# A change to a kernel

A Trainium2 kernel in raw Bass. Each change is traced through the code before it is run; then its result is given, and at the end why.

## The inputs

From the reference program:

~~~python
D_MODEL = 1024
BATCH = 1
SEQ = 512
DEPTH = 1
HEAD_DIM = 64
A_Q_HEADS = 6
A_KV_HEADS = 2
A_GROUPS = A_Q_HEADS // A_KV_HEADS
B_Q_HEADS = 6
B_KV_HEADS = 2
B_GROUPS = B_Q_HEADS // B_KV_HEADS
M_HEADS = 4
N_MEM = 256
GRID_W = 64
Q_BLOCK = 128
WINDOW = 128
ROPE_THETA = 10000.0
N_BRANCHES = 3
N_EXPERTS = 32
TOP_K = 4
D_EXPERT = D_MODEL
SWIGLU_ALPHA = 1.702
SWIGLU_LIMIT = 7.0
MOE_BLOCK = 128
EPS = 1e-6
A_Q = A_Q_HEADS * HEAD_DIM
A_KV = A_KV_HEADS * HEAD_DIM
B_Q = B_Q_HEADS * HEAD_DIM
B_KV = B_KV_HEADS * HEAD_DIM
M_Q = M_HEADS * HEAD_DIM
GATE_W = N_BRANCHES * D_MODEL
IN_WIDTH = A_Q + 2 * A_KV + B_Q + 2 * B_KV + M_Q + GATE_W
kernel_name = "hybrid_gated_gqa_window_memory_moe_encoder"
_drawn_inputs = setup_inputs
def setup_inputs(seed: int = 0) -> dict:
    key = jax.random.key(seed)
    ks = jax.random.split(key, 24)
    f32 = jnp.float32
    w = lambda k, shape, fan_in: jax.random.normal(k, shape, f32) * fan_in ** -0.5
    gain = lambda k, shape: 1.0 + 0.02 * jax.random.normal(k, shape, f32)
    small = lambda k, shape, sc: sc * jax.random.normal(k, shape, f32)
    L = DEPTH
    return {
        "x": jax.random.normal(ks[0], (BATCH, SEQ, D_MODEL), f32),
        "mem": jax.random.normal(ks[1], (BATCH, N_MEM, D_MODEL), f32),
        "norm_mix": gain(ks[2], (L, D_MODEL)),
        "w_in": w(ks[3], (L, D_MODEL, IN_WIDTH), D_MODEL),
        "q_norm_a": gain(ks[4], (L, HEAD_DIM)),
        "k_norm_a": gain(ks[5], (L, HEAD_DIM)),
        "sink_b": small(ks[6], (L, B_Q_HEADS), 0.5),
        "norm_mem": gain(ks[7], (L, D_MODEL)),
        "w_mem_kv": w(ks[8], (L, D_MODEL, 2 * M_Q), D_MODEL),
        "w_branch_a": w(ks[9], (L, A_Q, D_MODEL), A_Q),
        "w_branch_b": w(ks[10], (L, B_Q, D_MODEL), B_Q),
        "w_branch_m": w(ks[11], (L, M_Q, D_MODEL), M_Q),
        "w_out": w(ks[12], (L, D_MODEL, D_MODEL), D_MODEL),
        "norm_ffn": gain(ks[13], (L, D_MODEL)),
        "w_router": w(ks[14], (L, D_MODEL, N_EXPERTS), D_MODEL),
        "b_router": small(ks[15], (L, N_EXPERTS), 0.01),
        "w_gate_up": w(ks[16], (L, N_EXPERTS, D_MODEL, 2 * D_EXPERT), D_MODEL),
        "b_gate_up": small(ks[17], (L, N_EXPERTS, 2 * D_EXPERT), 0.02),
        "w_down": w(ks[18], (L, N_EXPERTS, D_EXPERT, D_MODEL), D_EXPERT),
        "b_down": small(ks[19], (L, N_EXPERTS, D_MODEL), 0.02),
        "norm_final": gain(ks[20], (D_MODEL,)),
    }
def setup_inputs(seed=0):
    import zlib
    import numpy as np
    out = dict(_drawn_inputs(seed))
    spreads = {}
    factors = {'norm_mix': 3.018,
     'q_norm_a': 6.422,
     'k_norm_a': 7.023,
     'sink_b': 61.576,
     'norm_mem': 5.471,
     'b_gate_up': 18.361,
     'b_down': 21.312,
     'norm_final': 8.678,
     'norm_ffn': 4.428,
     'b_router': 6.634}
    for name, (base, spread) in spreads.items():
        noise = np.random.default_rng([zlib.crc32(name.encode()), seed]).standard_normal(out[name].shape)
        drawn = base * np.exp(spread * noise) if base else spread * noise
        out[name] = __import__('jax').numpy.asarray(drawn.astype(out[name].dtype))
    for name, factor in factors.items():
        out[name] = (out[name] * factor).astype(out[name].dtype)
    return out
~~~

## The kernel

This version passes the check below. Parts that the changes do not touch are left out, as marked.

~~~python
from contextlib import ExitStack
import numpy as np
import concourse.bass as bass
from concourse import mybir
ALU = mybir.AluOpType
ACT = mybir.ActivationFunctionType
AX_X = mybir.AxisListType.X
F32 = mybir.dt.float32
F32R = mybir.dt.float32r
BF16 = mybir.dt.bfloat16
I32 = mybir.dt.int32
U32 = mybir.dt.uint32
P = 128
D = 1024
SEQ = 512
TB = SEQ // P
KD = D // P
N_MEM = 256
MB = N_MEM // P
HD = 64
N_Q = 6
GROUPS = 3
M_HEADS = 4
GRID_W = 64
EPS = 1e-6
SCALE = HD ** -0.5
MASKED = -1e30
N_EXP = 32
TOP_K = 4
ALPHA = 1.702
LIMIT = 7.0
SLOTS = 128
MAX_JOBS = (SEQ * TOP_K + N_EXP * (SLOTS - 1)) // SLOTS + 1
NJ = MAX_JOBS + MAX_JOBS % 2 + 1
QA, KA, VA = 0, 384, 512
QB, KB, VB = 640, 1024, 1152
QM, GATES = 1280, 1536
COLS = 512
UNIT = KD * COLS
W_ROPE = 4 * TB * HD
CONST_W = 3 * P + 8 + 2 * P
def constants():
# ... lines 43 to 51 left out
    rope = np.stack([np.concatenate([row_c, col_c], 1), np.concatenate([row_s, col_s], 1), full_c, full_s])
    rope = rope.reshape(4, TB, P, HD).transpose(2, 0, 1, 3).reshape(P, W_ROPE)
# ... lines 54 to 61 left out
    before = (p[:, None] < p[None, :]).astype(np.float32)
# ... lines 63 to 67 left out
class Tally:
    def __init__(self, eng, sem, start=0):
        self.eng, self.sem, self.n = eng, sem, start
    def inc(self, ins):
        ins.then_inc(self.sem, 1)
        self.n += 1
    def link(self, ins):
        self.inc(ins)
        self.eng.wait_ge(self.sem, self.n)
def encoder_kernel(nc, x, mem, norm_mix, w_in, q_norm_a, k_norm_a, sink_b, norm_mem, w_mem_kv,
# ... lines 78 to 80 left out
    with ctx:
        KIB = 1024
        base = -(-nc.sbuf_base // 32) * 32
        ctx.enter_context(nc.sbuf_tensor("whole_sbuf", [P, (nc.sbuf_usable_end - base - 64) // 4], F32))
        def sb(name, shape, dt, at):
            return nc.alloc_sbuf_tensor_at(name, shape, dt, offset=base + at)
        def sem(name):
            return ctx.enter_context(nc.semaphore(name))
        wh = [sb(f"w_high{i}", [P, UNIT], F32R, at) for i, at in enumerate((0, 16 * KIB, 128 * KIB))]
        wl = [sb(f"w_low{i}", [P, UNIT], F32R, at) for i, at in enumerate((32 * KIB, 48 * KIB, 144 * KIB))]
        raw = [sb(f"w_raw{i}", [P, UNIT], F32, (64 + 16 * i) * KIB) for i in range(4)]
        x_sb = sb("x_sb", [P, TB, D], F32, 96 * KIB)
        mem_sb = sb("mem_sb", [P, MB, D], F32, 112 * KIB)
        mix_gain = sb("mix_gain", [P, D], F32, 120 * KIB)
        mem_gain = sb("mem_gain", [P, D], F32, 124 * KIB)
        proj = sb("proj", [P, TB, GATES], F32, 96 * KIB)
        squares = sb("squares", [P, TB, COLS], F32, 120 * KIB)
        probs = sb("probs", [P, TB, COLS], F32, 120 * KIB)
# ... lines 99 to 102 left out
        mem_hi = sb("mem_hi", [P, KD, N_MEM], F32R, 160 * KIB)
        mem_lo = sb("mem_lo", [P, KD, N_MEM], F32R, 168 * KIB)
        y_t = sb("y_t", [P, KD, SEQ], F32, 160 * KIB)
        kv_mem = sb("kv_mem", [P, MB, COLS], F32, 166 * KIB)
        merged = sb("merged", [P, TB, D], F32, 160 * KIB)
        h2 = sb("h2", [P, TB, D], F32, 160 * KIB)
        bias_f = sb("bias_f", [96, 3 * D], F32, 176 * KIB)
        q_t = sb("q_t", [P, N_Q, SEQ], F32, 176 * KIB)
        k_t = sb("k_t", [P, SEQ], F32, 188 * KIB)
        probs_t = sb("probs_t", [P, TB, SEQ], F32, 190 * KIB)
        rope_sb = sb("rope_sb", [P, 4, TB, HD], F32, 190 * KIB)
        rope_cos = sb("rope_cos", [P, 512], F32, 194 * KIB)
        rope_sin = sb("rope_sin", [P, 512], F32, 196 * KIB)
        head_gain = sb("head_gain", [P, 8, HD], F32, 188 * KIB)
        gate_sb = sb("gate_sb", [P, TB, COLS], F32, 176 * KIB)
        gated = sb("gated", [P, 2, COLS], F32, 184 * KIB)
        x2 = sb("x2", [P, TB, D], F32, 176 * KIB)
        ffn_gain = sb("ffn_gain", [P, D], F32, 192 * KIB)
        at = 198 * KIB
        def small(name, shape, dt):
            nonlocal at
            t = sb(name, shape, dt, at)
            size = int(np.prod(shape[1:])) * (2 if dt == BF16 else 4)
            at += -(-size // 32) * 32
            return t
        band = small("band", [P, 3, P], BF16)
        sinks = small("sinks", [P, N_Q], F32)
        sinks8 = small("sinks8", [P, N_Q, TB], F32)
        row_ss = small("row_ss", [P, 8], F32)
        row_ms = small("row_ms", [P, 8], F32)
        row_rt = small("row_rt", [P, 8], F32)
        row_rstd = small("row_rstd", [P, 8], F32)
        head_ss = small("head_ss", [P, 32], F32)
        head_rt = small("head_rt", [P, 32], F32)
        head_max = small("head_max", [P, 2, TB], F32)
        neg_max = small("neg_max", [P, 2, TB], F32)
        row_sum = small("row_sum", [P, 2, TB], F32)
        sink_exp = small("sink_exp", [P, 2, TB], F32)
        row_inv = small("row_inv", [P, 2, TB], F32)
# ... lines 142 to 147 left out
        ident_b = sb("ident_b", [P, P], BF16, 206 * KIB + 1056)
# ... lines 149 to 153 left out
        before = small("before", [P, P], F32)
# ... lines 155 to 206 left out
        ps = ctx.enter_context(nc.psum_tensor("ps", [P, 8, 512], F32))
        h2_rows = nc.dram_tensor("h2_rows", (SEQ + SLOTS, D), F32).ap()
        x_rows = nc.dram_tensor("x_rows", (SEQ + SLOTS, D), F32).ap()
        x_in = [sem(f"x_in{t}") for t in range(TB)]
        mem_in = sem("mem_in")
        const_in = sem("const_in")
        gains_in = sem("gains_in")
        rope_in = sem("rope_in")
        band_in = sem("band_in")
        bias_in = sem("bias_in")
        raw_in = [sem(f"raw_in{i}") for i in range(2)]
        part_in = [sem(f"part_in{i}") for i in range(8)]
        x2_in = sem("x2_in")
        router_in = sem("router_in")
        ones_ready = sem("ones_ready")
        pool_chain = sem("pool_chain")
        dve_chain = sem("dve_chain")
# ... lines 224 to 233 left out
        gemm_ps = sem("gemm_ps")
        proj_done = sem("proj_done")
        rope_done = sem("rope_done")
# ... lines 237 to 239 left out
        qk_low = sem("qk_low")
        qk_high = sem("qk_high")
        score_ps = sem("score_ps")
        max_ready = sem("max_ready")
        exp_done = sem("exp_done")
        sink_done = sem("sink_done")
        probs_ready = sem("probs_ready")
        pt_ps = sem("pt_ps")
        pt_done = sem("pt_done")
# ... lines 249 to 313 left out
        def heads_split(dst, src, nk):
            parts = []
            for g in range(2):
                for j in range(GROUPS):
                    parts.append((dst[:, :, (2 * j + g) * HD:(2 * j + g + 1) * HD],
                                  src[:, :, (GROUPS * g + j) * HD:(GROUPS * g + j + 1) * HD]))
            return parts
        def unit_parts(u):
            r = kview(raw[u % 2], KD, COLS)
            if u == 0:
                return heads_split(r[:, :, 0:384], w_in_k[:, :, QA:KA], KD) + [(r[:, :, 384:512], w_in_k[:, :, KA:VA])]
            if u == 1:
                return [(r[:, :, 0:128], w_in_k[:, :, VA:QB])] + heads_split(r[:, :, 128:512], w_in_k[:, :, QB:KB], KD)
            if u == 2:
                return [(r, w_in_k[:, :, KB:GATES])]
# ... lines 329 to 332 left out
            half, branch = (u - 4) // 2 // 3, (u - 4) // 2 % 3
            if u % 2 == 0:
                c = GATES + branch * D + half * COLS
                return [(r, w_in_k[:, :, c:c + COLS])]
            n = slice(half * COLS, (half + 1) * COLS)
            if branch == 2:
                return [(r[:, 0:2, :], w_branch_m[0].rearrange("(k p) n -> p k n", p=P)[:, :, n])]
# ... lines 340 to 346 stand in the diff
        for n in UNIT_TB:
            GEMMS.append(GEMMS[-1] + n)
        RAW_BASE, loads = [], [0, 0]
# ... lines 350 to 355 left out
        def split_high(act, u):
            act.wait_ge(raw_in[u % 2], RAW_BASE[u])
            if u >= 2:
                act.wait_ge(gemm_ps, GEMMS[u - 1])
            for a, b in halves(u):
                nc.scalar.activation(wh[u % 2][:, a * COLS:b * COLS], raw[u % 2][:, a * COLS:b * COLS],
                                     ACT.Copy).then_inc(wh_done, 1)
        def split_low(dve, u):
            for n, (a, b) in enumerate(halves(u)):
# ... lines 365 to 379 stand in the diff
        wgu = w_gate_up[0].rearrange("e (k p) n -> e p k n", p=P)
        wdn = w_down[0].rearrange("e (k p) n -> e p k n", p=P)
        PARTS, HALF = 12, UNIT // 2
# ... lines 383 to 399 left out
        W1, G1 = 2 * UNITS, GEMMS[UNITS]
        def wait_low(eng, i, m):
            for parts, done, start in ((POOL_PARTS, wl_pool, 0), (DVE_PARTS, wl_done, W1)):
                if m % PARTS in parts:
                    eng.wait_ge(done, i * (2 * len(parts)) + (start + m // PARTS * len(parts) + parts.index(m % PARTS) + 1))
# ... lines 405 to 409 left out
        def _(sp):
# ... lines 411 to 415 left out
            def load_unit(u):
                if u >= 2:
                    sp.wait_ge(wl_done, 2 * (u - 1))
                for dst, src in unit_parts(u):
                    sp.dma_start(dst, src).then_inc(raw_in[u % 2], 16)
            load_unit(0)
            load_unit(1)
            for t in range(MB):
                sp.dma_start(mem_sb[:, t, :], mem[0, t * P:(t + 1) * P, :]).then_inc(mem_in, 16)
            sp.dma_start(rope_sb[:].rearrange("p a t d -> p (a t d)"), rope).then_inc(rope_in, 16)
            for h in range(8):
                gain = q_norm_a if h < N_Q else k_norm_a
                sp.dma_start(head_gain[:, h, :], gain.to_broadcast([P, HD])).then_inc(rope_in, 16)
            sp.dma_start(sinks[:], sink_b.to_broadcast([P, N_Q])).then_inc(rope_in, 16)
            for u in range(2, UNITS):
                load_unit(u)
            sp.wait_ge(y_ps, NH)
            sp.dma_start(ffn_gain[:], norm_ffn.to_broadcast([P, D])).then_inc(router_in, 16)
            sp.wait_ge(gemm_ps, GEMMS[16])
            sp.dma_start(router_w[:], w_router[0].rearrange("(k p) e -> p k e", p=P)).then_inc(router_in, 16)
            sp.dma_start(router_b[:], b_router[0].rearrange("(e a) -> e a", a=1)).then_inc(router_in, 16)
            sp.dma_start(before[:], fixed[:, 2 * P + 8:3 * P + 8]).then_inc(router_in, 16)
# ... lines 438 to 479 left out
        def _(act):
            act.dma_start(mix_gain[:], norm_mix.to_broadcast([P, D])).then_inc(gains_in, 16)
            act.dma_start(mem_gain[:], norm_mem.to_broadcast([P, D])).then_inc(gains_in, 16)
            for t in range(TB):
                act.wait_ge(x_in[t], 16)
                nc.scalar.activation(ps[:, 2 * t:2 * t + 2, :], x_sb[:, t, :].rearrange("p (a n) -> p a n", a=2), ACT.Square,
                                     accum_out=row_ss[:, t:t + 1]).then_inc(sq_done, 1)
            act.wait_ge(ms_ready, 1)
            nc.scalar.activation(row_rt[:, 0:4], row_ms[:, 0:4], ACT.Sqrt).then_inc(rt_ready, 1)
            for k in range(KD):
                act.wait_ge(tr_ps, k + 1)
                nc.scalar.activation(h_hi[:, k, :], ps[:, k % 4, :], ACT.Copy).then_inc(h_hi_done, 1)
            split_high(act, 0)
            split_high(act, 1)
            act.wait_ge(mem_in, 16 * MB)
            for t in range(MB):
                act.wait_ge(sq_done, TB)
                nc.scalar.activation(ps[:, 4 + 2 * t:6 + 2 * t, :], mem_sb[:, t, :].rearrange("p (a n) -> p a n", a=2),
                                     ACT.Square, accum_out=row_ss[:, 4 + t:5 + t]).then_inc(sq_done, 1)
            act.wait_ge(ms_ready, 2)
            nc.scalar.activation(row_rt[:, 4:6], row_ms[:, 4:6], ACT.Sqrt).then_inc(rt_ready, 1)
            def take_proj(u, dst):
                for t in range(UNIT_TB[u]):
                    if u == 0 and t == 2:
                        act.wait_ge(tr_ps, KD + 4)
                    act.wait_ge(gemm_ps, GEMMS[u] + t + 1)
                    nc.scalar.activation(dst(t), ps[:, BANK[u] + t, :], ACT.Copy).then_inc(proj_done, 1)
            take_proj(0, lambda t: proj[:, t, 0:COLS])
            for q in range(KD // 2):
                act.wait_ge(tr_ps, KD + q + 1)
                nc.scalar.activation(mem_hi[:, 2 * q:2 * q + 2, :], ps[:, 4 + q, :].rearrange("p (k m) -> p k m", k=2),
                                     ACT.Copy).then_inc(h_hi_done, 1)
            split_high(act, 2)
            act.wait_ge(ms_ready, 3)
            nc.scalar.activation(head_rt[:], head_ss[:], ACT.Sqrt).then_inc(rt_ready, 1)
            take_proj(1, lambda t: proj[:, t, COLS:2 * COLS])
# ... lines 516 to 544 stand in the diff
                    act.wait_ge(y_ps, n)
                for qb in range(TB):
                    act.wait_ge(pt_ps, TB * n + qb + 1)
                    lo, hi = window(qb)[:2] if kind == "b" else (0, WIDTH[kind] // P)
                    nc.scalar.activation(probs_t[:, lo:hi, qb * P:(qb + 1) * P],
                                         ps[:, 4 + qb % 2, 0:(hi - lo) * P].rearrange("p (c q) -> p c q", q=P),
                                         ACT.Copy).then_inc(pt_done, 1)
            def take_y(n):
                half, chunk = HEADS[n][2:]
                act.wait_ge(y_ps, n + 1)
                nc.scalar.activation(y_t[HD * half:HD * (half + 1), chunk, :], ps[HD * half:HD * (half + 1), 6 + n % 2, :],
# ... lines 556 to 561 stand in the diff
                if n + 1 in FIRST:
                    take_y(n)
                    act.wait_ge(score_ps, TB * (n + 1))
                    prepare(FIRST[n + 1])
                    exps(n + 1)
                elif n + 1 < NH:
# ... lines 568 to 571 left out
            act.wait_ge(y_done, NH)
            nc.scalar.activation(y_hi[:], y_t[:], ACT.Copy).then_inc(y_hi_done, 1)
            for i in range(6):
                g = 4 + 2 * i
                for t in range(TB):
                    act.wait_ge(gemm_ps, GEMMS[g] + t + 1)
# ... lines 578 to 582 left out
            for k in range(KD):
                act.wait_ge(mt_ps, k + 1)
                nc.scalar.activation(h_hi[:, k, :], ps[:, k, :], ACT.Copy).then_inc(m_hi_done, 1)
            for t in range(TB):
# ... lines 587 to 589 left out
                nc.scalar.activation(ps[:, 2:4, :], x2[:, t, :].rearrange("p (a n) -> p a n", a=2), ACT.Square,
                                     accum_out=row_ss[:, t:t + 1]).then_inc(sq2_done, 1)
# ... lines 592 to 599 left out
            for t in range(TB):
                act.wait_ge(top_ready, t + 1)
                nc.scalar.activation(top_e[:, t, :], top_v[:, t, 0:TOP_K], ACT.Exp, bias=top_neg[:, t:t + 1],
                                     accum_out=top_sum[:, t:t + 1]).then_inc(top_exp, 1)
# ... lines 604 to 618 left out
            n_pairs = act.value_load(job_table[0:1, 1, 0:1], min_val=SEQ * TOP_K // SLOTS // 2, max_val=NJ // 2)
            with act.Fori(0, n_pairs) as i:
                for b in range(2):
# ... lines 622 to 638 left out
                    for n in range(2):
                        nc.scalar.activation(y_sb[:, n * COLS:(n + 1) * COLS], ps[:, 4 + n, :], ACT.Copy,
                                             scale=slot_gate[:, b:b + 1]).then_inc(y_ready, 1)
# ... lines 642 to 648 left out
        def _(pool):
# ... lines 650 to 689 left out
            n_pairs = pool.value_load(job_table[0:1, 1, 0:1], min_val=SEQ * TOP_K // SLOTS // 2, max_val=NJ // 2)
# ... lines 691 to 709 left out
        def _(dve):
            step = Tally(dve, dve_chain)
            dve.wait_ge(sq_done, TB)
            nc.vector.tensor_scalar(row_ms[:, 0:4], row_ss[:, 0:4], 1.0 / D, EPS, ALU.mult, ALU.add).then_inc(ms_ready, 1)
# ... lines 714 to 716 left out
            for t in range(TB):
                nc.vector.scalar_tensor_tensor(out=x_sb[:, t, :], in0=x_sb[:, t, :], scalar=row_rstd[:, t:t + 1], in1=mix_gain[:],
                                               op0=ALU.mult, op1=ALU.mult).then_inc(xs_ready, 1)
# ... lines 720 to 722 left out
            split_low(dve, 0)
            split_low(dve, 1)
            dve.wait_ge(sq_done, TB + MB)
            nc.vector.tensor_scalar(row_ms[:, 4:6], row_ss[:, 4:6], 1.0 / D, EPS, ALU.mult, ALU.add).then_inc(ms_ready, 1)
            dve.wait_ge(rt_ready, 2)
            step.link(nc.vector.reciprocal(row_rstd[:, 4:6], row_rt[:, 4:6]))
            for t in range(MB):
                nc.vector.scalar_tensor_tensor(out=mem_sb[:, t, :], in0=mem_sb[:, t, :], scalar=row_rstd[:, 4 + t:5 + t], in1=mem_gain[:],
                                               op0=ALU.mult, op1=ALU.mult).then_inc(xs_ready, 1)
            for q in range(KD // 2):
                dve.wait_ge(h_hi_done, KD + q + 1)
                nc.vector.tensor_tensor(mem_lo[:, 2 * q:2 * q + 2, :], ps[:, 4 + q, :].rearrange("p (k m) -> p k m", k=2),
                                        mem_hi[:, 2 * q:2 * q + 2, :].bitcast(F32), ALU.subtract).then_inc(h_lo_done, 1)
            split_low(dve, 2)
            dve.wait_ge(rope_in, 16 * 10)
            dve.wait_ge(proj_done, TB)
            step.link(nc.vector.tensor_tensor(squares[:], proj[:, :, 0:COLS], proj[:, :, 0:COLS], ALU.mult))
            step.link(nc.vector.tensor_reduce(head_ss[:], squares[:].rearrange("p t (h d) -> p (t h) d", d=HD), AX_X, ALU.add))
            nc.vector.tensor_scalar(head_ss[:], head_ss[:], 1.0 / HD, EPS, ALU.mult, ALU.add).then_inc(ms_ready, 1)
            dve.wait_ge(rt_ready, 3)
            step.link(nc.vector.reciprocal(head_ss[:], head_rt[:]))
            heads = [proj[:, t, 0:COLS].rearrange("p (h d) -> p h d", d=HD) for t in range(TB)]
            for t in range(TB):
                step.inc(nc.vector.tensor_tensor(heads[t], heads[t],
                                                 head_ss[:, 8 * t:8 * t + 8].rearrange("p (h a) -> p h a", a=1).to_broadcast([P, 8, HD]), ALU.mult))
            dve.wait_ge(dve_chain, step.n)
            for t in range(TB):
                step.inc(nc.vector.tensor_tensor(heads[t], heads[t], head_gain[:], ALU.mult))
            dve.wait_ge(dve_chain, step.n)
            def rotate(t, c0, table, groups):
                v = proj[:, t, c0:c0 + COLS]
                w = HD // groups // 2
                step.inc(nc.vector.tensor_tensor(rope_cos[:].rearrange("p (h d) -> p h d", d=HD), v.rearrange("p (h d) -> p h d", d=HD),
                                                 rope_sb[:, table, t, :].rearrange("p (h d) -> p h d", h=1).to_broadcast([P, 8, HD]), ALU.mult))
                for s in range(2):
                    o = rope_sin[:].rearrange("p (h g s w) -> p h g s w", g=groups, s=2, w=w)[:, :, :, s, :]
                    a = v.rearrange("p (h g s w) -> p h g s w", g=groups, s=2, w=w)[:, :, :, 1 - s, :]
                    m = rope_sb[:, table + 1, t, :].rearrange("p (h g s w) -> p h g s w", h=1, g=groups, s=2, w=w)[:, :, :, s, :]
                    step.inc(nc.vector.tensor_tensor(o, a, m.to_broadcast([P, 8, groups, w]), ALU.mult))
                dve.wait_ge(dve_chain, step.n)
# ... lines 763 to 797 stand in the diff
            for n in range(NH):
                if n in FIRST:
# ... lines 800 to 807 stand in the diff
            for i in range(6):
                half, branch = i // 3, i % 3
                split_low(dve, 6 + 2 * i)
                for t in range(TB):
                    dve.wait_ge(gemm_ps, GEMMS[5 + 2 * i] + t + 1)
                    dve.wait_ge(gate_done, TB * i + t + 1)
                    m = merged[:, t, half * COLS:(half + 1) * COLS]
                    if branch == 0:
                        nc.vector.tensor_tensor(m, ps[:, 4 + t, :], gate_sb[:, t, :], ALU.mult).then_inc(gated_done, 1)
                        continue
                    adds = TB * (2 * half + branch - 1) + t
                    if adds:
                        dve.wait_ge(merge_done, adds)
                    nc.vector.tensor_tensor(gated[:, t % 2, :], ps[:, 4 + t, :], gate_sb[:, t, :], ALU.mult).then_inc(gated_done, 1)
                    dve.wait_ge(gated_done, TB * i + t + 1)
                    nc.vector.tensor_tensor(m, m, gated[:, t % 2, :], ALU.add).then_inc(merge_done, 1)
                split_low(dve, 7 + 2 * i)
# ... lines 825 to 828 left out
            for n in range(2):
                for t in range(TB):
                    dve.wait_ge(gemm_ps, GEMMS[16 + n] + t + 1)
                    v = x2[:, t, n * COLS:(n + 1) * COLS]
                    nc.vector.tensor_tensor(v, v, ps[:, 4 * n + t, :], ALU.add).then_inc(x2_done, 1)
# ... lines 834 to 836 left out
                    nc.vector.tensor_scalar(row_ms[:, t:t + 1], row_ss[:, t:t + 1], 1.0 / D, EPS, ALU.mult, ALU.add).then_inc(ms2_ready, 1)
# ... lines 838 to 841 left out
                    nc.vector.scalar_tensor_tensor(out=h2[:, t, :], in0=x2[:, t, :], scalar=row_rstd[:, t:t + 1], in1=ffn_gain[:],
                                                   op0=ALU.mult, op1=ALU.mult).then_inc(h2_done, 1)
# ... lines 844 to 864 left out
            for t in range(TB):
                ins = nc.vector.tensor_tensor(chosen_sum[:, t + 1, :], chosen_sum[:, t, :], chosen[:, t, :], ALU.add)
# ... lines 867 to 948 left out
            n_pairs = dve.value_load(job_table[0:1, 1, 0:1], min_val=SEQ * TOP_K // SLOTS // 2, max_val=NJ // 2)
# ... lines 950 to 987 left out
            for t in range(TB):
# ... lines 989 to 992 left out
                nc.vector.scalar_tensor_tensor(out=xf[:, t, :], in0=xf[:, t, :], scalar=f_rstd[:, t:t + 1], in1=final_gain[:],
                                               op0=ALU.mult, op1=ALU.mult).then_inc(out_ready, 1)
        @block.tensor
        def _(pe):
            def three(bank, hi, lo, w_hi, w_lo, start, stop):
                nc.tensor.matmul(bank, hi, w_hi, start=start, stop=False)
                nc.tensor.matmul(bank, hi, w_lo, start=False, stop=False)
                return nc.tensor.matmul(bank, lo, w_hi, start=False, stop=stop)
            def gemm(u, hi, lo, free):
                n_k = UNIT_K[u]
                mid = halves(u)[0][1]
                h_w, l_w = kview(wh[u % 2], n_k, COLS), kview(wl[u % 2], n_k, COLS)
                for t in range(UNIT_TB[u]):
                    free(t)
                    for k in range(n_k):
                        if t == 0 and k in (0, mid):
                            pe.wait_ge(wl_done, 2 * u + (2 if k else 1))
                        m = slice(t * P, (t + 1) * P)
                        last = three(ps[:, BANK[u] + t, :], hi[:, k, m], lo[:, k, m], h_w[:, k, :], l_w[:, k, :], k == 0, k == n_k - 1)
                    last.then_inc(gemm_ps, 1)
            def turn(bank, col, src):
                n = src.shape[0]
                return nc.tensor.transpose(ps[0:src.shape[1], bank, col:col + n], src, ident[0:n, 0:n])
            pe.wait_ge(const_in, 48)
            pe.wait_ge(xs_ready, TB)
            for k in range(KD):
                if k >= 4:
                    pe.wait_ge(h_lo_done, k - 3)
                for t in range(TB):
                    last = turn(k % 4, t * P, x_sb[:, t, k * P:(k + 1) * P])
                last.then_inc(tr_ps, 1)
            gemm(0, h_hi, h_lo, lambda t: pe.wait_ge(h_lo_done, KD))
            pe.wait_ge(xs_ready, TB + MB)
            for k in range(KD):
                for t in range(MB):
                    last = turn(4 + k // 2, (k % 2) * N_MEM + t * P, mem_sb[:, t, k * P:(k + 1) * P])
                if k % 2:
# ... lines 1030 to 1091 stand in the diff
                    v = [kv_mem[:, c, N_MEM + (chunk - 6) * P:N_MEM + (chunk - 5) * P] for c in range(MB)]
# ... lines 1093 to 1113 stand in the diff
                        pe.wait_ge(exp_done, TB * NH)
                    else:
                        pe.wait_ge(gate_done, TB * (i - 1) + t + 1)
                def branch_bank(t):
# ... lines 1118 to 1121 left out
                gemm(4 + 2 * i, h_hi, h_lo, gate_bank)
                k0 = (0, 3, 6)[i % 3]
                gemm(5 + 2 * i, y_hi[:, k0:, :], y_lo[:, k0:, :], branch_bank)
            for k in range(KD):
# ... lines 1126 to 1130 left out
                for t in range(TB):
                    last = turn(k, t * P, merged[:, t, k * P:(k + 1) * P])
                last.then_inc(mt_ps, 1)
            for u in (16, 17):
                gemm(u, h_hi, h_lo, lambda t: pe.wait_ge(m_lo_done, KD))
            for t in range(TB):
# ... lines 1137 to 1140 left out
                for k in range(KD):
                    last = turn(k // 4, (k % 4) * P, h2[:, t, k * P:(k + 1) * P])
                last.then_inc(h2t_ps, 1)
                pe.wait_ge(h2t_a, t + 1)
                pe.wait_ge(h2t_d, t + 1)
                for k in range(KD):
                    last = nc.tensor.matmul(ps[0:N_EXP, 4 + t, 0:P], router_w[:, k, :], h2_t[:, k, :], start=k == 0, stop=k == KD - 1)
                last.then_inc(lt_ps, 1)
# ... lines 1149 to 1151 left out
            nc.tensor.matmul(ps[:, 0, 0:(TB + 1) * N_EXP], ones[:], chosen_sum[:].rearrange("p t e -> p (t e)"), start=True, stop=False,
                             skip_group_check=True)
            nc.tensor.matmul(ps[:, 0, 0:P], before[:], chosen[:].rearrange("p t e -> p (t e)"), start=False, stop=True,
                             skip_group_check=True).then_inc(place_ps, 1)
# ... lines 1156 to 1161 left out
            for t in range(TB):
                last = turn(4, t * P, route_gate[:, t, :])
# ... lines 1164 to 1167 left out
            for t in range(TB):
                nc.tensor.matmul(ps[:, 5, t * 64:t * 64 + NJ], place_t[:, t, :], job_hot[0:N_EXP, :], start=True, stop=True)
                last = nc.tensor.matmul(ps[:, 6, t * 64:t * 64 + NJ], gate_t[:, t, :], job_hot[0:N_EXP, :], start=True, stop=True)
            last.then_inc(jobs_ps, 1)
            def slots(n):
                pe.wait_ge(slot_hot_ready, n + 1)
                for t in range(TB):
                    last = nc.tensor.matmul(ps[:, 7, 0:4], slot_hot[:, t, :], slot_rhs[:, t, :], start=t == 0, stop=t == TB - 1)
                last.then_inc(slot_ps, 1)
            def turn_tokens(s, h):
                for k in range(4):
                    last = turn(7 - h, k * P, xg[s][:, (4 * h + k) * P:(4 * h + k + 1) * P])
                last.then_inc(xt_ps, 1)
            def bias(bank, s, table, n):
# ... lines 1182 to 1187 left out
            n_pairs = pe.value_load(job_table[0:1, 1, 0:1], min_val=SEQ * TOP_K // SLOTS // 2, max_val=NJ // 2)
            with pe.Fori(0, n_pairs) as i:
                for b in range(2):
                    j = i * 2 + b
                    def turn_act(h):
                        pe.wait_ge(act_ready, j * 2 + h + 1)
                        for k in range(4):
                            last = turn(7 - h, k * P, act_sb[:, k * P:(k + 1) * P])
# ... lines 1196 to 1241 left out
    fixed, rope = constants()
# ... lines 1243 to 1251 left out
~~~

## The check

Each version is built for the chip and then run in the instruction-level simulator with its race detector on. The run must end, and the outputs must be finite and agree with the reference within bounds. A version can fail by a data race, a semaphore race, a deadlock, NaN or inf, wrong values, a read of memory that it has not written, or a refusal by the build. The simulator fills memory that was never written with NaN and refuses most reads of bytes that still belong to an earlier tile. The race detector takes semaphore waits and drains, with what follows from them, as order. Queue order serves between TensorE's matmuls and transposes, except in the row-tile case below; on another engine it does not order a compute instruction's write after an earlier compute instruction's read, whatever the distance. It also counts as data races, when nothing orders them, two engines on one PSUM bank and 32-partition quadrant, reads included; two matmuls from different row tiles of one tiling mode into one bank and quadrant; and two Pool instructions in which different Q7 cores both read or both write the same 16 partitions, the cores being counted from each operand's start partition. A wait on an engine's compute instruction covers its earlier compute instructions. Most reads of SBUF or PSUM bytes last written under another tensor's name are refused, padding included.

## Change 1, to the kernel above

~~~diff
--- before.py
+++ after.py
@@ -340,7 +340,7 @@
             w = (w_branch_a, w_branch_b)[branch][0].rearrange("(g j d) n -> g d j n", g=2, d=HD)
             return [(r[HD * g:HD * (g + 1), 0:GROUPS, :], w[g][:, :, n]) for g in range(2)]
         UNITS = 18
-        BANK = [4 * (u % 2) for u in range(18)]
+        BANK = [0 if u == 3 else 4 * (u % 2) for u in range(18)]
         UNIT_K = [KD] * 4 + [KD, 3, KD, 3, KD, 2] * 2 + [KD, KD]
         UNIT_TB = [TB, TB, TB, MB] + [TB] * 14
         GEMMS = [0]
@@ -365,15 +365,17 @@
                 dve.wait_ge(wh_done, 2 * u + n + 1)
                 nc.vector.tensor_tensor(wl[u % 2][:, a * COLS:b * COLS], raw[u % 2][:, a * COLS:b * COLS],
                                         wh[u % 2][:, a * COLS:b * COLS].bitcast(F32), ALU.subtract).then_inc(wl_done, 1)
-        HEADS = [("m", m // 2 + GROUPS * (m % 2), m % 2, 6 + m // 2) for m in range(M_HEADS)]
-        HEADS += [("a", GROUPS * g + j, g, j) for g in range(2) for j in range(GROUPS)]
+        HEADS = [("a", GROUPS * g + j, g, j) for g in range(2) for j in range(GROUPS)]
+        HEADS += [("m", m // 2 + GROUPS * (m % 2), m % 2, 6 + m // 2) for m in range(M_HEADS)]
         HEADS += [("b", GROUPS * g + j, g, GROUPS + j) for g in range(2) for j in range(GROUPS)]
         NH = len(HEADS)
-        FIRST = {0: 0, M_HEADS: 1, M_HEADS + N_Q: 2}
+        FIRST = {n: "amb".index(HEADS[n][0]) for n in range(NH) if n == 0 or HEADS[n][0] != HEADS[n - 1][0]}
+        FIRST_B = M_HEADS + N_Q
         WIDTH = {"m": N_MEM, "a": SEQ, "b": 3 * P}
-        PREP_BANKS = [0, 3, 7, 11]
-        PREP_LOW = [0, 3, 7, 11]
-        PREP_HIGH = [0, 2, 5, 8]
+        PAIRS = (GROUPS, M_HEADS // 2, GROUPS)
+        PREP_BANKS = [0, 4, 7, 11]
+        PREP_LOW = [0, 4, 7, 11]
+        PREP_HIGH = [0, 3, 5, 8]
         def window(qb):
             lo, hi = max(qb - 1, 0), min(qb + 2, TB)
             return lo, hi, lo - (qb - 1)
@@ -516,29 +518,27 @@
             split_high(act, 3)
             take_proj(2, lambda t: proj[:, t, 2 * COLS:3 * COLS])
             split_high(act, 4)
-            act.wait_ge(gemm_ps, GEMMS[4])
-            take_proj(3, lambda t: kv_mem[:, t, :])
             split_high(act, 5)
             def prepare(b):
-                n_pairs = 2 if b == 0 else GROUPS
-                for j in range(n_pairs):
+                for j in range(PAIRS[b]):
                     act.wait_ge(qk_ps, PREP_BANKS[b] + j + 1)
                     nc.scalar.activation(q_t[0:HD, j, :], ps[0:HD, 4 + j, :], ACT.Copy).then_inc(qk_low, 1)
                 act.wait_ge(qk_ps, PREP_BANKS[b + 1])
-                nc.scalar.activation(k_t[:], ps[:, 4 + n_pairs, :], ACT.Copy).then_inc(qk_low, 1)
+                nc.scalar.activation(k_t[:], ps[:, 4 + PAIRS[b], :], ACT.Copy).then_inc(qk_low, 1)
             def exps(n):
                 kind = HEADS[n][0]
                 w = WIDTH[kind]
-                act.wait_ge(max_ready, n + 1)
-                for qb in range(TB):
-                    if n:
-                        act.wait_ge(pt_ps, TB * (n - 1) + qb + 1)
-                    nc.scalar.activation(probs[:, qb, 0:w], ps[:, qb, 0:w], ACT.Exp, bias=neg_max[:, n % 2, qb:qb + 1],
-                                         scale=SCALE, accum_out=row_sum[:, n % 2, qb:qb + 1]).then_inc(exp_done, 1)
-                if kind == "b":
-                    h = HEADS[n][1]
-                    nc.scalar.activation(sink_exp[:, n % 2, :], neg_max[:, n % 2, :], ACT.Exp,
-                                         bias=sinks[:, h:h + 1]).then_inc(sink_done, 1)
+                for half in range(2):
+                    act.wait_ge(max_ready, 2 * n + half + 1)
+                    for qb in range(2 * half, 2 * half + 2):
+                        if n:
+                            act.wait_ge(pt_ps, TB * (n - 1) + qb + 1)
+                        nc.scalar.activation(probs[:, qb, 0:w], ps[:, qb, 0:w], ACT.Exp, bias=neg_max[:, n % 2, qb:qb + 1],
+                                             scale=SCALE, accum_out=row_sum[:, n % 2, qb:qb + 1]).then_inc(exp_done, 1)
+                    if kind == "b":
+                        h, qs = HEADS[n][1], slice(2 * half, 2 * half + 2)
+                        nc.scalar.activation(sink_exp[:, n % 2, qs], neg_max[:, n % 2, qs], ACT.Exp,
+                                             bias=sinks[:, h:h + 1]).then_inc(sink_done, 1)
             def take_probs_t(n):
                 kind = HEADS[n][0]
                 if n:
@@ -556,6 +556,8 @@
                                      ACT.Copy).then_inc(y_done, 1)
             act.wait_ge(q_zero, 1)
             prepare(0)
+            act.wait_ge(gemm_ps, GEMMS[4])
+            take_proj(3, lambda t: kv_mem[:, t, :])
             exps(0)
             for n in range(NH):
                 take_probs_t(n)
@@ -763,35 +765,34 @@
                 step.link(nc.vector.tensor_tensor(v, rope_cos[:], rope_sin[:], ALU.add))
             for t in range(TB):
                 rotate(t, QA, 0, 2)
-            split_low(dve, 3)
-            dve.wait_ge(proj_done, 3 * TB)
-            for t in range(TB):
-                rotate(t, QB, 2, 1)
             nc.vector.tensor_scalar(sinks8[:], sinks[:].rearrange("p (h a) -> p h a", a=1).to_broadcast([P, N_Q, TB]), 1.0 / SCALE, None,
                                     ALU.mult).then_inc(rope_done, 1)
+            split_low(dve, 3)
             split_low(dve, 4)
             split_low(dve, 5)
             def prepare(b):
-                for j in range(2 if b == 0 else GROUPS):
+                for j in range(PAIRS[b]):
                     dve.wait_ge(qk_ps, PREP_BANKS[b] + j + 1)
                     nc.vector.tensor_copy(q_t[HD:P, GROUPS + j, :], ps[HD:P, 4 + j, :]).then_inc(qk_high, 1)
-            def maxima(n):
+            def maxima(n, half):
                 kind, h = HEADS[n][:2]
-                dve.wait_ge(score_ps, TB * (n + 1))
-                m = head_max[:, n % 2, :]
-                step.link(nc.vector.tensor_reduce(m, ps[:, 0:TB, 0:WIDTH[kind]], AX_X, ALU.max))
+                qs = slice(2 * half, 2 * half + 2)
+                dve.wait_ge(score_ps, TB * n + 2 * half + 2)
+                m = head_max[:, n % 2, qs]
+                step.link(nc.vector.tensor_reduce(m, ps[:, qs, 0:WIDTH[kind]], AX_X, ALU.max))
                 if kind == "b":
-                    step.link(nc.vector.tensor_tensor(m, m, sinks8[:, h, :], ALU.max))
-                nc.vector.tensor_scalar(neg_max[:, n % 2, :], m, -SCALE, None, ALU.mult).then_inc(max_ready, 1)
-            def normalise(n):
+                    step.link(nc.vector.tensor_tensor(m, m, sinks8[:, h, qs], ALU.max))
+                nc.vector.tensor_scalar(neg_max[:, n % 2, qs], m, -SCALE, None, ALU.mult).then_inc(max_ready, 1)
+            def normalise(n, half):
                 kind = HEADS[n][0]
-                total = row_sum[:, n % 2, :]
-                dve.wait_ge(exp_done, TB * (n + 1))
+                qs = slice(2 * half, 2 * half + 2)
+                total = row_sum[:, n % 2, qs]
+                dve.wait_ge(exp_done, TB * n + 2 * half + 2)
                 if kind == "b":
-                    dve.wait_ge(sink_done, n - M_HEADS - N_Q + 1)
-                    step.link(nc.vector.tensor_tensor(total, total, sink_exp[:, n % 2, :], ALU.add))
-                step.link(nc.vector.reciprocal(row_inv[:, n % 2, :], total))
-                for qb in range(TB):
+                    dve.wait_ge(sink_done, 2 * (n - FIRST_B) + half + 1)
+                    step.link(nc.vector.tensor_tensor(total, total, sink_exp[:, n % 2, qs], ALU.add))
+                step.link(nc.vector.reciprocal(row_inv[:, n % 2, qs], total))
+                for qb in range(2 * half, 2 * half + 2):
                     p = probs[:, qb, 0:WIDTH[kind]]
                     nc.vector.tensor_scalar(p, p, row_inv[:, n % 2, qb:qb + 1], None, ALU.mult).then_inc(probs_ready, 1)
             dve.wait_ge(q_zero, 1)
@@ -800,8 +801,15 @@
                     if n:
                         dve.wait_ge(score_ps, TB * n)
                     prepare(FIRST[n])
-                maxima(n)
-                normalise(n)
+                for half in range(2):
+                    maxima(n, half)
+                for half in range(2):
+                    normalise(n, half)
+                if n < TB:
+                    dve.wait_ge(proj_done, 3 * TB)
+                    rotate(n, QB, 2, 1)
+                    if n == TB - 1:
+                        nc.vector.tensor_copy(row_inv[:, 0, 0:1], row_inv[:, 0, 0:1]).then_inc(rope_done, 1)
             dve.wait_ge(y_hi_done, 1)
             nc.vector.tensor_tensor(y_lo[:], y_t[:], y_hi[:].bitcast(F32), ALU.subtract).then_inc(y_lo_done, 1)
             dve.wait_ge(y_lo_done, 1)
@@ -1030,62 +1038,60 @@
                     last.then_inc(tr_ps, 1)
             gemm(1, h_hi, h_lo, lambda t: pe.wait_ge(h_lo_done, KD + t + 1))
             gemm(2, h_hi, h_lo, lambda t: pe.wait_ge(proj_done, t + 1))
-            gemm(3, mem_hi, mem_lo, lambda t: pe.wait_ge(proj_done, TB + t + 1))
             def prepare(n):
                 b = FIRST[n]
-                if b == 0:
-                    pe.wait_ge(proj_done, 3 * TB + MB)
+                if n == 0:
+                    pe.wait_ge(proj_done, 2 * TB)
+                    pe.wait_ge(rope_done, 1)
                 else:
                     pe.wait_ge(pt_done, TB * n)
                     pe.wait_ge(y_done, n)
-                    pe.wait_ge(rope_done, 1)
-                n_pairs = 2 if b == 0 else GROUPS
-                q0, k0 = ((QM, None), (QA, KA), (QB, KB))[b]
-                for j in range(n_pairs):
+                    pe.wait_ge(rope_done, 2)
+                q0, k0 = ((QA, KA), (QM, None), (QB, KB))[b]
+                for j in range(PAIRS[b]):
                     for t in range(TB):
                         last = turn(4 + j, t * P, proj[:, t, q0 + j * P:q0 + (j + 1) * P])
                     last.then_inc(qk_ps, 1)
                 for c in range(4):
-                    src = kv_mem[:, c % 2, (c // 2) * P:(c // 2 + 1) * P] if b == 0 else proj[:, c, k0:k0 + P]
-                    last = turn(4 + n_pairs, c * P, src)
+                    src = kv_mem[:, c % 2, (c // 2) * P:(c // 2 + 1) * P] if k0 is None else proj[:, c, k0:k0 + P]
+                    last = turn(4 + PAIRS[b], c * P, src)
                 last.then_inc(qk_ps, 1)
-            def scores(n):
+            def scores(n, qb):
                 kind, q, _, chunk = HEADS[n]
-                if n in FIRST:
+                if n in FIRST and qb == 0:
                     pe.wait_ge(qk_low, PREP_LOW[FIRST[n] + 1])
                     pe.wait_ge(qk_high, PREP_HIGH[FIRST[n] + 1])
-                if n == M_HEADS + N_Q:
+                if n == 0 and qb < MB:
+                    pe.wait_ge(proj_done, 3 * TB + qb + 1)
+                if n == FIRST_B and qb == 0:
                     pe.wait_ge(ones_ready, 1)
                     pe.wait_ge(band_in, 32)
-                for qb in range(TB):
-                    if n:
-                        pe.wait_ge(exp_done, TB * (n - 1) + qb + 1)
-                    q_b = q_t[:, q, qb * P:(qb + 1) * P]
-                    if kind == "b":
-                        lo, hi, off = window(qb)
-                        nc.tensor.matmul(ps[:, qb, off * P:(off + hi - lo) * P], q_b, k_t[:, lo * P:hi * P],
-                                         start=True, stop=False, skip_group_check=True)
-                        nc.tensor.matmul(ps[:, qb, 0:P], ident_b[:], band[:, 0 if qb else 2, :],
-                                         start=False, stop=False, skip_group_check=True)
-                        last = nc.tensor.matmul(ps[:, qb, 2 * P:3 * P], ident_b[:], band[:, 1 if qb < TB - 1 else 2, :],
-                                                start=False, stop=True, skip_group_check=True)
-                    else:
-                        keys = k_t[:, (chunk - 6) * N_MEM:(chunk - 5) * N_MEM] if kind == "m" else k_t[:]
-                        last = nc.tensor.matmul(ps[:, qb, 0:WIDTH[kind]], q_b, keys, start=True, stop=True)
-                    last.then_inc(score_ps, 1)
-            def turn_probs(n):
+                if n:
+                    pe.wait_ge(exp_done, TB * (n - 1) + qb + 1)
+                q_b = q_t[:, q, qb * P:(qb + 1) * P]
+                if kind == "b":
+                    lo, hi, off = window(qb)
+                    nc.tensor.matmul(ps[:, qb, off * P:(off + hi - lo) * P], q_b, k_t[:, lo * P:hi * P],
+                                     start=True, stop=False, skip_group_check=True)
+                    nc.tensor.matmul(ps[:, qb, 0:P], ident_b[:], band[:, 0 if qb else 2, :],
+                                     start=False, stop=False, skip_group_check=True)
+                    last = nc.tensor.matmul(ps[:, qb, 2 * P:3 * P], ident_b[:], band[:, 1 if qb < TB - 1 else 2, :],
+                                            start=False, stop=True, skip_group_check=True)
+                else:
+                    keys = k_t[:, (chunk - 6) * N_MEM:(chunk - 5) * N_MEM] if kind == "m" else k_t[:]
+                    last = nc.tensor.matmul(ps[:, qb, 0:WIDTH[kind]], q_b, keys, start=True, stop=True)
+                last.then_inc(score_ps, 1)
+            def turn_probs(n, qb):
                 kind = HEADS[n][0]
-                for qb in range(TB):
-                    pe.wait_ge(probs_ready, TB * n + qb + 1)
-                    if qb >= 2 or n:
-                        pe.wait_ge(pt_done, TB * n + qb - 1)
-                    lo, hi, off = window(qb) if kind == "b" else (0, WIDTH[kind] // P, 0)
-                    for c in range(hi - lo):
-                        last = turn(4 + qb % 2, c * P, probs[:, qb, (off + c) * P:(off + c + 1) * P])
-                    last.then_inc(pt_ps, 1)
+                pe.wait_ge(probs_ready, TB * n + qb + 1)
+                if qb >= 2 or n:
+                    pe.wait_ge(pt_done, TB * n + qb - 1)
+                lo, hi, off = window(qb) if kind == "b" else (0, WIDTH[kind] // P, 0)
+                for c in range(hi - lo):
+                    last = turn(4 + qb % 2, c * P, probs[:, qb, (off + c) * P:(off + c + 1) * P])
+                last.then_inc(pt_ps, 1)
             def times_v(n):
                 kind, _, _, chunk = HEADS[n]
-                pe.wait_ge(pt_done, TB * (n + 1))
                 if n >= 2:
                     pe.wait_ge(y_done, n - 1)
                 if kind == "m":
@@ -1093,21 +1099,27 @@
                 else:
                     v0 = VA if kind == "a" else VB
                     v = [proj[:, c, v0:v0 + P] for c in range(TB)]
-                for c, v_c in enumerate(v):
-                    lo, hi = (max(c - 1, 0), min(c + 2, TB)) if kind == "b" else (0, TB)
-                    last = nc.tensor.matmul(ps[:, 6 + n % 2, lo * P:hi * P], v_c, probs_t[:, c, lo * P:hi * P],
-                                            start=c == 0, stop=c == len(v) - 1, skip_group_check=True)
+                for qb in range(TB):
+                    pe.wait_ge(pt_done, TB * n + qb + 1)
+                    lo, hi = window(qb)[:2] if kind == "b" else (0, len(v))
+                    for c in range(lo, hi):
+                        last = nc.tensor.matmul(ps[:, 6 + n % 2, qb * P:(qb + 1) * P], v[c], probs_t[:, c, qb * P:(qb + 1) * P],
+                                                start=c == lo, stop=c == hi - 1)
                 last.then_inc(y_ps, 1)
             prepare(0)
-            scores(0)
+            gemm(3, mem_hi, mem_lo, lambda t: pe.wait_ge(proj_done, 2 * TB + t + 1))
+            for qb in range(TB):
+                scores(0, qb)
             for n in range(NH):
-                if n + 1 < NH and n + 1 not in FIRST:
-                    scores(n + 1)
-                turn_probs(n)
+                for qb in range(TB):
+                    if n + 1 < NH and n + 1 not in FIRST:
+                        scores(n + 1, qb)
+                    turn_probs(n, qb)
                 times_v(n)
                 if n + 1 in FIRST:
                     prepare(n + 1)
-                    scores(n + 1)
+                    for qb in range(TB):
+                        scores(n + 1, qb)
             for i in range(6):
                 def gate_bank(t):
                     if i == 0:
~~~

### Trace

1. Hunks, in order.
 - `BANK`: unit 3 moves from banks 4-5 to banks 0-1.
 - `HEADS`, `FIRST`, `PAIRS`, `PREP_*`: head order becomes a (0-5), m (6-9), b (10-15).
 - ACT: `take_proj(3)` moves after `prepare(0)`; `exps` works by halves; `sink_done` counts two per head.
 - DVE: the QB `rotate` calls move from before the head loop into it, one per head for n = 0..3; `rope_done` becomes 1 after the QA rotation and 2 after the QB rotation; `maxima` and `normalise` are halved.
 - PE: `gemm(3)` comes after `prepare(0)`; `scores` and `turn_probs` work per block; `times_v` accumulates per query block.

2. Constants. a has 3 pairs plus k, so 4 `qk_ps`; m has 2+1 = 3; b has 4: totals 0, 4, 7, 11. `qk_low` agrees: 0, 4, 7, 11. `qk_high`: 3, 2, 3 gives 0, 3, 5, 8. `FIRST` = {0: 0, 6: 1, 10: 2}, and `FIRST_B` = 10. The tables agree.

3. Can PE and ACT wait on each other around unit 3? `GEMMS` = 0, 4, 8, 12, 14. ACT's `split_high(act, 5)` waits `gemm_ps` 14, hence all of `gemm(3)`, which PE issues after `prepare(0)`. PE's `prepare(0)` needs `proj_done` 8 and `rope_done` 1. The latter follows the QA rotation and `sinks8` on DVE, which need only unit 0, the rope loads and ACT's third Sqrt. `gemm(3)` needs `split_low(3)`, fed by `split_high(3)`, and `proj_done` 9 and 10, from `take_proj(2)`. All of these precede `split_high(5)` on ACT. No cycle.

4. PSUM around the same place. `prepare(0)` writes banks 4-7; unit 1 left them when `proj_done` reached 8. `gemm(3)` writes bank 0 after `proj_done` 9 and bank 1 after 10, so unit 2's reads of those banks are over. `scores(0, 0)` waits `proj_done` 13 and `scores(0, 1)` waits 14, covering `take_proj(3)`; blocks 2 and 3 follow, and the 14 already passed covers ACT's reads of banks 2 and 3. `turn_probs` into banks 4-5 follows `qk_low` 4 and `qk_high` 3. Closed.

5. Halved maxima. `maxima(n, 0)` waits `score_ps` 4n+2 and reads banks 0-1; half 1 waits 4n+4 and reads banks 2-3. ACT waits `max_ready` 2n+1, then 2n+2. `scores(n+1, qb)` waits `exp_done` 4n+qb+1, which itself follows the maxima. For b, `sink_done` goes 1, 2 at n = 10, matching `2 * (n - FIRST_B) + half + 1`. Closed by these counts.

6. `times_v`: each query block forms a whole group in bank 6+n%2, and groups run one after another in disjoint columns. The next `start=True` clears bits, not data, as the Trainium skill's PSUM page states, and the earlier block is already complete. For b, block qb takes keys from `window(qb)`, exactly the chunks `take_probs_t` wrote. Closed.

7. SBUF lifetimes under the new order. `k_t` (188-190 KiB) shares bytes with `head_gain` (2 KiB at 188): its last DVE read precedes `rope_done` 1, then PE, `qk_ps`, and ACT's copy. Closed. `kv_mem` at 166-170 KiB lies over `mem_hi` and `mem_lo`, but ACT waits `gemm_ps` 14 first. `y_t` chunks 0-2 occupy 160-166 KiB and chunks 6-7 occupy 172-176 KiB, missing `kv_mem`; b chunks come after the m heads. Closed.

8. What do the moved QB rotations touch? `rotate(n, QB, 2, 1)` reads `rope_sb[:, 2, t, :]` and `rope_sb[:, 3, t, :]`, and writes then reads `rope_cos` and `rope_sin`. The offsets: `rope_sb` is 4·4·64·4 = 4096 B at 190 KiB, so 190-194; `rope_cos` is 194-196; `rope_sin` is 196-198. `probs_t` is 4·512·4 = 8192 B at 190 KiB, so 190-198. It covers all three. None of these declarations is altered by the diff.

9. Is the rotation ordered against `probs_t`'s writer at n = 0? ACT's `take_probs_t(0)` waits `pt_ps` 1, raised by `turn_probs(0, 0)`, which waits `probs_ready` 1. DVE raises that at the first multiply of `normalise(0, 0)`, before `rotate(0, ...)`. For an a head ACT then writes `probs_t[:, 0:4, 0:128]`. Chunk 1 begins at 192 KiB, bytes 0-511. `rotate(0)` reads `rope_sb[:, 2, 0, :]`, which is 2·4·64·4 = 2048 B in: 192 KiB, bytes 0-255. The same bytes.

10. Does a wait order the two? After `normalise(0, 1)` DVE waits only `proj_done` 12, long met, and its own `dve_chain`. `exp_done` 4 covers ACT instructions before `take_probs_t`, none of them this copy. In the other direction, ACT waits only `pt_ps`, reaching at most `probs_ready` 4, before the rotation. Neither way is ordered.

11. The same holds for writes. `rope_cos` lies over `probs_t` chunk 2 and `rope_sin` over chunk 3; both DVE and ACT write there, and PE's `times_v(0)` reads those chunks after `pt_done`, which says nothing of DVE's `rotate(0, QB, 2, 1)`. Two unordered writers and a reader on the same bytes, whichever engine is quicker.

12. Trip n = 1: `pt_ps` gates head 1's exps on head 0's transposes, and the ACT loop's first action for n = 0 is `take_probs_t(0)`. The call of `exps(1)` is in a left-out line. If it follows that copy, as the visible order suggests, `rotate(1)` reads table bytes already overwritten under the name `probs_t`, a refused read. In trip 0 this can also occur if ACT's first copy wins. In the earlier order all four QB rotations preceded the first `maxima`, hence the first `probs_t` write.

13. The remaining wait, `rope_done` 2 before `prepare` at n = 6, is reached at n = 3 after the linked rotation. It protects `proj`, not the rope tables.

14. Weighing: the banks, counts and unit order hold. The overlap of the `probs_t` bytes with `rope_sb`, `rope_cos` and `rope_sin` in trip 0 is unordered on every schedule and met at the first head. The refused read of overwritten tables is a rival report of the same fault, and wrong values would come later. A data race is the forecast.

Verdict before the run: it fails with a data race (chance of passing: 3 in 100).

### Result

The version failed with a data race.

~~~text
RaceCondition: Single-core race (core 0)
READ(rope_sb_80) without proper synchronization with prior op WRITE(probs_t_79) which is Activation instruction #58, but this READ is only synchronized with Activation instructions through #57.
Prior Instruction I-763 : ACT Activation wait:S[pt_ps]>=1 out=[dt.float32@probs_t_79_set:[[2048, 128], [512, 4], [1, 128]]] in=[dt.float32@ps_set+2048:[[4096, 128], [1, 512]], 0, 1, 0] func=ActivationFunctionType.Copy  update:S[pt_done]++1
Current Instruction I-1828 : DVE TensorTensor wait:S[proj_done]>=12 out=[dt.float32@rope_cos_81_set:[[512, 128], [1, 512]]] in=[dt.float32@proj_63_set+640:[[6144, 128], [1, 512]], dt.float32@rope_sb_80_set+512:[[1024, 128], [0, 8], [1, 64]]] op=AluOpType.mult  update:S[dve_chain]++1
~~~

## Trying a fix

Steps 9 and 10 already found this fault. ACT's I-763 is the first `probs_t` copy, behind `pt_ps` 1; DVE's I-1828 is the first multiply of `rotate(0, QB, 2, 1)`, behind `proj_done` 12, covering ACT only through #57, one short of #58.

~~~diff
--- before.py
+++ after.py
@@ -804,11 +804,12 @@
                 for half in range(2):
                     maxima(n, half)
+                if n == 0:
+                    dve.wait_ge(proj_done, 3 * TB)
+                    for t in range(TB):
+                        rotate(t, QB, 2, 1)
                 for half in range(2):
                     normalise(n, half)
-                if n < TB:
-                    dve.wait_ge(proj_done, 3 * TB)
-                    rotate(n, QB, 2, 1)
-                    if n == TB - 1:
-                        nc.vector.tensor_copy(row_inv[:, 0, 0:1], row_inv[:, 0, 0:1]).then_inc(rope_done, 1)
+                if n == TB - 1:
+                    nc.vector.tensor_copy(row_inv[:, 0, 0:1], row_inv[:, 0, 0:1]).then_inc(rope_done, 1)
             dve.wait_ge(y_hi_done, 1)
             nc.vector.tensor_tensor(y_lo[:], y_t[:], y_hi[:].bitcast(F32), ALU.subtract).then_inc(y_lo_done, 1)
~~~

All four QB rotations now end before `normalise(0, 0)` raises `probs_ready` 1, which gates `pt_ps` 1 and so ACT's first `probs_t` copy. ACT passes `proj_done` 12 before `exps(0)`, so no cycle arises. The rotations write only `proj` columns 640 to 1151, unread by the a heads. `rope_done` 2 keeps its place, after `row_inv` is written. What is left is a hidden fault in the halved loops or left-out lines. Chance of passing: 88 in 100.

The patched version passed the check.

The run confirms that nothing else stops this version; it was not run on a chip. The patch cures the fault, but gives up spreading the QB rotations over heads 0 to 3.

The cause is wrong in "behind `proj_done` 12, covering ACT only through #57". `proj_done` 12 comes with the last copy of `take_proj(2)`, fourteen ACT instructions earlier; #57 is the fourth Exp of `exps(0)`, which DVE's wait for `exp_done` 4 covers. The rotations also write `rope_cos` and `rope_sin`, not only `proj`; the patch puts those writes before the first `probs_t` copy too.

## Why change 1 failed

The deciding rule is the check's: a read after another engine's write needs a wait that covers the write, and program order on DVE supplies none against ACT. In the kernel before, all four QB rotations preceded the first `maxima`, so the chain to `pt_ps` ordered them.

A chip would be harmed (not run): the Trainium skill's architecture page says engines run in parallel without a semaphore, so ACT's copy can land before the rotation reads its table, which spoils the cosines. If `rotate(0, QB, 2, 1)` ends first, trip 0 escapes, but `rotate(1, QB, 2, 1)` then reads overwritten table bytes, given that the left-out call of `exps(1)` follows the copy.

The trace in hindsight. The forecast was right. Steps 8 to 10 decided it: byte ranges, the chain to ACT's first copy, and the absent wait; the message shows exactly that pair.

Step 3 is false in "need only unit 0, the rope loads and ACT's third Sqrt": on DVE's queue `split_low(dve, 2)` and the `mem_lo` subtractions come first, so unit 2's weights and the memory transposes are needed too. None of these waits for `prepare(0)`, so its no-cycle finding stands.

Step 12's trip 1 rested on the left-out call of `exps(1)`, and said so. Its "if ACT's first copy wins" is the order reported, though as a race, not a refused read. The overlapping writes of step 11 were not reported. The patched version ends the QB rotations before the first write of `probs_t`, so it has neither.

To carry over. When work is moved later past the first use of another buffer, compare the byte ranges of every table and scratch tile it touches with those of every buffer that overlaps them, and find what orders each pair of accesses of which at least one is a write.
